# A change to a kernel

A Trainium2 kernel in raw Bass for eight cores. Each change is traced through the code before it is run; then its result is given, and at the end why.

## The reference

~~~python
import math
import jax, jax.numpy as jnp
from jax import lax
import numpy as np
D_MODEL = 1024
BATCH = 16
SEQ = 2048
DEPTH = 1
N_META = 16
D_MIX = D_MODEL
C_CONV = D_MIX // 2
CONV_GROUPS = 8
CONV_WIDTH = 31
GLA_V = D_MIX - C_CONV
GLA_HEADS = 4
GLA_DV = GLA_V // GLA_HEADS
GLA_DK = GLA_DV // 2
GLA_K = GLA_HEADS * GLA_DK
GATE_RANK = 16
GATE_TAU = 16.0
CHUNK = 64
META_PAD = CHUNK - N_META
D_FF = int(math.ceil(D_MODEL * 8 / 3 / 256) * 256)
RMS_EPS = 1e-6
LN_EPS = 1e-5
IN_SPLITS = [C_CONV, C_CONV, GLA_K, GLA_K, GLA_V, GLA_V, GATE_RANK]
D_IN = sum(IN_SPLITS)
kernel_name = "hymba_conformer_conv_gla_hybrid"
def rms_norm(x, g):
    xf = x.astype(jnp.float32)
    y = xf * lax.rsqrt(jnp.mean(xf * xf, axis=-1, keepdims=True) + RMS_EPS)
    return (y * g.astype(jnp.float32)).astype(x.dtype)
def conv_group(u_val, u_gate, conv_w, conv_b, ln_g, ln_b):
    v = u_val * jax.nn.sigmoid(u_gate)
    y = lax.conv_general_dilated(
        v, conv_w[:, None, :].astype(v.dtype),
        window_strides=(1,), padding=((CONV_WIDTH - 1, 0),),
        dimension_numbers=("NWC", "WIO", "NWC"),
        feature_group_count=C_CONV) + conv_b
    yf = y.astype(jnp.float32)
    mu = jnp.mean(yf, axis=-1, keepdims=True)
    var = jnp.mean(jnp.square(yf - mu), axis=-1, keepdims=True)
    yf = (yf - mu) * lax.rsqrt(var + LN_EPS) * ln_g.astype(jnp.float32) + ln_b.astype(jnp.float32)
    return jax.nn.silu(yf).astype(u_val.dtype)
def _to_chunks(t, d):
    b, lp, _ = t.shape
    return t.reshape(b, lp // CHUNK, CHUNK, GLA_HEADS, d).transpose(0, 1, 3, 2, 4)
def gla_group(q, k, v, g, gate_lr, w_gate2, gate_b, norm_g):
    dt = q.dtype
    bsz, seq_len, _ = q.shape
    f = lambda t: t.astype(jnp.float32)
    log_a = jax.nn.log_sigmoid(f(gate_lr) @ f(w_gate2) + f(gate_b)) / GATE_TAU
    pad = lambda t: jnp.pad(f(t), ((0, 0), (META_PAD, 0), (0, 0)))
    qc = _to_chunks(pad(q), GLA_DK) * (GLA_DK ** -0.5)
    kc = _to_chunks(pad(k), GLA_DK)
    vc = _to_chunks(pad(v), GLA_DV)
    bc = jnp.cumsum(_to_chunks(pad(log_a), GLA_DK), axis=3)
    b_last = bc[:, :, :, -1:, :]
    q_in = qc * jnp.exp(bc)
    k_in = kc * jnp.exp(-bc)
    causal = jnp.tril(jnp.ones((CHUNK, CHUNK), dtype=bool))
    scores = jnp.einsum("bnhid,bnhjd->bnhij", q_in, k_in)
    scores = jnp.where(causal, scores, 0.0)
    o_intra = jnp.einsum("bnhij,bnhje->bnhie", scores, vc)
    kv = jnp.einsum("bnhjd,bnhje->bnhde", kc * jnp.exp(b_last - bc), vc)
    decay = jnp.exp(b_last[:, :, :, 0, :])
    def step(state, inp):
        dec, kv_n = inp
        return dec[..., None] * state + kv_n, state
    s0 = jnp.zeros((bsz, GLA_HEADS, GLA_DK, GLA_DV), jnp.float32)
    _, s_prev = lax.scan(step, s0, (decay.swapaxes(0, 1), kv.swapaxes(0, 1)))
    s_prev = s_prev.swapaxes(0, 1)
    o_inter = jnp.einsum("bnhid,bnhde->bnhie", q_in, s_prev)
    o = (o_intra + o_inter).transpose(0, 1, 3, 2, 4).reshape(bsz, -1, GLA_HEADS, GLA_DV)[:, META_PAD:]
    o = o * lax.rsqrt(jnp.mean(o * o, axis=-1, keepdims=True) + RMS_EPS) * f(norm_g)
    o = o * jax.nn.silu(f(g)).reshape(bsz, seq_len, GLA_HEADS, GLA_DV)
    return o.reshape(bsz, seq_len, GLA_V).astype(dt)
def swiglu(x, w_gate, w_up, w_down):
    return (jax.nn.silu(x @ w_gate) * (x @ w_up)) @ w_down
def setup_inputs(seed: int = 0) -> dict:
    key = jax.random.key(seed)
    ks = jax.random.split(key, 20)
    n = lambda k, shape, s: jax.random.normal(k, shape, jnp.float32) * s
    return {
        "x": n(ks[0], (BATCH, SEQ, D_MODEL), 1.0),
        "meta_tokens": n(ks[1], (N_META, D_MODEL), 1.0),
        "norm_mix_g": 1.0 + n(ks[2], (DEPTH, D_MODEL), 0.02),
        "w_in": n(ks[3], (DEPTH, D_MODEL, D_IN), D_MODEL ** -0.5),
        "conv_w": n(ks[4], (DEPTH, CONV_WIDTH, C_CONV), CONV_WIDTH ** -0.5),
        "conv_b": n(ks[5], (DEPTH, C_CONV), 0.02),
        "conv_ln_g": 1.0 + n(ks[6], (DEPTH, C_CONV), 0.02),
        "conv_ln_b": n(ks[7], (DEPTH, C_CONV), 0.02),
        "gla_w_gate2": n(ks[8], (DEPTH, GATE_RANK, GLA_K), GATE_RANK ** -0.5),
        "gla_gate_b": n(ks[9], (DEPTH, GLA_K), 0.1),
        "gla_norm_g": 1.0 + n(ks[10], (DEPTH, GLA_DV), 0.02),
        "w_out": n(ks[11], (DEPTH, D_MIX, D_MODEL), D_MIX ** -0.5),
        "norm_ffn_g": 1.0 + n(ks[12], (DEPTH, D_MODEL), 0.02),
        "w_ffn_gate": n(ks[13], (DEPTH, D_MODEL, D_FF), D_MODEL ** -0.5),
        "w_ffn_up": n(ks[14], (DEPTH, D_MODEL, D_FF), D_MODEL ** -0.5),
        "w_ffn_down": n(ks[15], (DEPTH, D_FF, D_MODEL), D_FF ** -0.5),
        "norm_final_g": 1.0 + n(ks[16], (D_MODEL,), 0.02),
    }
def reference(x, meta_tokens, norm_mix_g, w_in, conv_w, conv_b, conv_ln_g, conv_ln_b,
              gla_w_gate2, gla_gate_b, gla_norm_g, w_out, norm_ffn_g, w_ffn_gate,
              w_ffn_up, w_ffn_down, norm_final_g):
    bsz = x.shape[0]
    meta = jnp.broadcast_to(meta_tokens[None].astype(x.dtype), (bsz, N_META, D_MODEL))
    h = jnp.concatenate([meta, x], axis=1)
    split_idx = list(np.cumsum(IN_SPLITS)[:-1])
    for l in range(DEPTH):
        u = rms_norm(h, norm_mix_g[l]) @ w_in[l]
        c_val, c_gate, q, k, v, g, gate_lr = jnp.split(u, split_idx, axis=-1)
        y_conv = conv_group(c_val, c_gate, conv_w[l], conv_b[l], conv_ln_g[l], conv_ln_b[l])
        y_gla = gla_group(q, k, v, g, gate_lr, gla_w_gate2[l], gla_gate_b[l], gla_norm_g[l])
        h = h + jnp.concatenate([y_conv, y_gla], axis=-1) @ w_out[l]
        h = h + swiglu(rms_norm(h, norm_ffn_g[l]), w_ffn_gate[l], w_ffn_up[l], w_ffn_down[l])
    y = rms_norm(h, norm_final_g)
    return y[:, N_META:]
~~~

## The kernel

This version passes the check below. Parts that the changes do not touch are left out, as marked.

~~~python
import contextlib
import heapq
import numpy as np
import concourse.bass as bass
import concourse.mybir as mybir
from concourse.bass_utils import run_bass_kernel_spmd
F32 = mybir.dt.float32
BF16 = mybir.dt.bfloat16
I32 = mybir.dt.int32
AF = mybir.ActivationFunctionType
ALU = mybir.AluOpType
AX = mybir.AxisListType
D = 1024
KC = 8
# ... lines 15 to 17 left out
NJ = 22
T = 512
NT = 4
NTAP = 31
N_CORES = 8
RMS_EPS = 1e-6
LN_EPS = 1e-5
NWM, NWF = 4, 4
NW = NWM + NWF
DMA_RATE = 320e3
# ... lines 28 to 30 left out
class Buf:
    def __init__(self, name, psum=False):
        self.name = name
        self.lw = None
        self.rd = []
        self.psum = psum
# ... lines 37 to 41 left out
        self.fn = fn
# ... lines 43 to 46 left out
        self.dkey = dkey
# ... lines 48 to 52 left out
        self.nbytes = 0
# ... lines 54 to 81 left out
class Prog:
    ENGS = ("pe", "act", "dve", "pool", "sp")
# ... lines 84 to 86 left out
        self.all = []
        self.rank = 0.0
    def add(self, eng, fn, R=(), W=(), dkey=None, after=()):
        op = Op(eng, fn, dkey is not None, dkey)
        deps = {}
        for b in R:
            if b.lw is not None:
                deps[id(b.lw)] = b.lw
            if b.psum:
                for r in b.rd:
                    if r.eng != eng:
                        deps[id(r)] = r
        for b in W:
            if b.lw is not None:
                deps[id(b.lw)] = b.lw
            for r in b.rd:
                deps[id(r)] = r
        for a in after:
            deps[id(a)] = a
        deps.pop(id(op), None)
        op.deps = list(deps.values())
        for b in R:
            b.rd.append(op)
        for b in W:
            b.lw = op
            b.rd = []
        if op.dma:
            self.dcount[dkey] = self.dcount.get(dkey, 0) + 16
            op.dval = self.dcount[dkey]
        op.rank = (self.rank, len(self.all))
        m = Meter(eng)
        if fn is not None:
            fn(m)
        op.cost, op.nbytes = m.cost, m.nbytes
        self.all.append(op)
        return op
    def schedule(self):
        for o in self.all:
            o.users, o.left, o.ready = [], len(o.deps), 0.0
        for o in self.all:
            for d in o.deps:
                d.users.append(o)
# ... lines 129 to 135 stand in the diff
                heapq.heappush(pend[o.eng], (0.0, o.rank, o))
        n = 0
        while n < len(self.all):
# ... lines 139 to 151 left out
                heapq.heappush(avail[e], (k, o))
# ... lines 153 to 160 stand in the diff
                if last_pool is not None and last_pool not in o.deps:
                    o.deps.append(last_pool)
                last_pool = o
            self.ops[e].append(o)
# ... lines 165 to 187 left out
    def emit(self, eng_name, eng, esem, dsem):
        seen = {}
        for b in self.ops[eng_name]:
            waits = {}
            for a in b.deps:
                if not self._needs_wait(a, b):
                    continue
                if a.dma:
                    s, v = dsem[a.dkey], (self.dcount[a.dkey] if a.dkey.startswith("const") else a.dval)
# ... lines 197 to 209 left out
            if b.dma:
                ins.then_inc(dsem[b.dkey], 16)
            elif b.sig:
                ins.then_inc(esem[eng_name], 1)
def merge(main, side, f0, f1):
    mt = sum(c for c, _ in main)
    st_ = sum(c for c, _ in side)
    out, done, i = [], 0.0, 0
    sdone = 0.0
    for c, fn in main:
        while i < len(side) and mt and done / mt >= f0 + (f1 - f0) * sdone / st_:
            out.append(side[i][1])
            sdone += side[i][0]
            i += 1
        out.append(fn)
        done += c
    out.extend(fn for _, fn in side[i:])
    return out
def build_program(nseq, seqlen):
# ... lines 229 to 249 left out
    with es:
# ... lines 251 to 253 left out
        xn_tm = [sb(f"xn_tm{i}", [128, D], BF16) for i in range(2)]
        xT = sb("xT", [128, KC, T], BF16)
        x2T = sb("x2T", [128, KC, T], BF16)
        yT = sb("yT", [128, KC, T], BF16)
# ... lines 258 to 261 left out
        csb = sb("csb", [128, 2, T])
# ... lines 263 to 266 left out
        k_tm = sb("k_tm", [128, NT, 2, 128], BF16)
# ... lines 268 to 281 left out
        stf = sb("stf", [128, 6, NT])
        sto = sb("sto", [128, 2, 6, 8])
        wring = [sb(f"wring{i}", [128, 2048], BF16) for i in range(NW)]
        gmix = sb("gmix", [128, D])
        gffn = sb("gffn", [128, D])
        gfin = sb("gfin", [128, D])
        wcv = sb("wcv", [128, 4, 4, 8, 32], BF16)
        ident = sb("ident", [128, 128], BF16)
# ... lines 290 to 309 left out
        convw4 = carve(8, 1, F32)[:, 0:128].rearrange("p (c g a) -> p c g a", c=4, g=4)
# ... lines 311 to 318 stand in the diff
        ysq = [rep[:, 2, c, 0:512] for c in range(4)]
        vflat = vT[:].rearrange("p c n -> p (c n)")
        ps = [es.enter_context(nc.psum_tensor(f"ps{i}", [128, 512], F32)) for i in range(8)]
        def build(wseq):
            P = Prog()
            Bh = [[Buf(f"h{s_}_{t}") for t in range(NT)] for s_ in range(2)]
            Bxn = [Buf(f"xn{i}") for i in range(3)]
            Bst = [Buf(f"st{i}") for i in range(2 * NT)]
            Bstf = Buf("stf")
            Bsto = [Buf(f"sto{i}") for i in range(2)]
            BxT = [Buf(f"xT{t}") for t in range(NT)]
            Bx2T = [Buf(f"x2T{t}") for t in range(NT)]
            ByTc = [Buf(f"yTc{c}") for c in range(4)]
            ByTg = [Buf(f"yTg{t}") for t in range(NT)]
# ... lines 333 to 335 left out
            Brep = [[Buf(f"rep{c}_{i}") for i in range(16)] for c in range(4)]
            Bycv = [Buf(f"ycv{c}") for c in range(4)]
            Bysq = [Buf(f"ysq{c}") for c in range(4)]
            Bsp = [Buf(f"sp{hp}") for hp in range(2)]
            Bcs = Buf("cs")
            Bmid = Buf("mid")
            Bemid = Buf("emid")
            Bq = [Buf(f"q{hp}") for hp in range(2)]
            Bk = [Buf(f"k{hp}") for hp in range(2)]
            Bktm = Buf("ktm")
# ... lines 346 to 355 left out
            Bact = [Buf(f"act{j}") for j in range(NJ)]
# ... lines 357 to 363 stand in the diff
            Bps = [Buf(f"ps{i}", psum=True) for i in range(8)]
            Bc = Buf("const")
            rr = {}
            def nxt(kind, n):
                i = rr.get(kind, 0)
                rr[kind] = (i + 1) % n
                return i
# ... lines 371 to 375 left out
            def mtm():
                i = nxt("mt", 4)
                return mtmp[i], Bmt[i]
            def ftm():
# ... lines 380 to 387 stand in the diff
            def slot_of(r, n):
                if r == 0:
                    return FIRST[n] if n < NF else LATER[0][(n - NF) % 4]
# ... lines 391 to 462 left out
            cload(wg2[:], wg2_d)
# ... lines 464 to 470 stand in the diff
            P.add("pool", lambda e: e.affine_select(out=mask[:], in_=mask[:], pattern=[[1, 128]],
                                                    compare_op=ALU.is_ge, fill=0.0, base=0,
                                                    channel_multiplier=-1), R=[Bmk], W=[Bmk])
            Bident = Buf("ident")
# ... lines 475 to 499 left out
            Bwcv = Buf("wcv")
            def build_wcv():
                P.add("dve", lambda e: e.tensor_tensor(
                    out=wcv[:].rearrange("p c g a n -> p (c g a) n"),
# ... lines 504 to 556 stand in the diff
                    ins = None
                    for kc in range(KC):
                        ins = e.matmul(pt_ap, lhsT=lhs(kc), rhs=rhs(kc), start=(kc == 0), stop=(kc == KC - 1))
                    return ins
                return f
            def mixer(hs, row0, first, meta, load, front=False):
                units = []
                keys = []
                def unit(cost, key="a"):
                    def deco(fn):
                        units.append((cost, fn))
                        keys.append(key)
                        return fn
                    return deco
                xni, xm = {}, []
                @unit(0.1)
                def _():
                    if load:
# ... lines 575 to 590 stand in the diff
                            for B_ in ByTc:
# ... lines 592 to 597 stand in the diff
                            if t == 0:
                                wt_g["v"] = wget(W_V, W_V + 1)
                            v_tile(xT, [BxT[t]], slice(t * 128, (t + 1) * 128), v_tm[:, t, :], Bvtm[t])
                if meta:
# ... lines 602 to 635 left out
                for c in range(4):
                    wt = {}
                    @unit(3.5)
                    def _(c=c):
# ... lines 640 to 643 left out
                        wv3 = wv[:].rearrange("p (k n) -> p k n", k=KC)
# ... lines 645 to 650 stand in the diff
                            P.add("act", lambda e, pg=pg, th=th, n=n: e.activation(out=th[:, 0:n], in_=pg[:, 0:n], func=AF.Tanh,
                                                                                  scale=0.5), R=[Bpg], W=[Bth])
                            pv, Bpv = mps()
                            P.add("pe", mm8(pv[:, 0:n], lambda kc: wv3[:, kc, cs], lambda kc, src=src: src[:, kc, :]),
# ... lines 655 to 665 left out
                        if c == 3 or (meta and c == 1):
                            cs_ = list(range(c - 1 if meta else 0, c + 1))
                            n0, ln = cs_[0] * 546, (len(cs_) - 1) * 546 + 540
                            for s_ in range(4):
                                for g in range(4):
                                    P.add("sp", lambda e, s_=s_, g=g: e.dma_start(
                                        out=rep[s_ * 32:(s_ + 1) * 32, g].rearrange("p c n -> p (c n)")[:, n0:n0 + ln],
                                        in_=vflat[g * 32:(g + 1) * 32, n0 + 2 + s_:n0 + 2 + s_ + ln]),
                                        R=[b_[k] for k in cs_ for b_ in (BvT, Bhist, Bycv, Bysq)],
                                        W=[Brep[k][g * 4 + s_] for k in cs_], dkey=f"rep{int(meta)}{c}_{s_}_{g}", after=lnread)
                        if c == 3:
# ... lines 677 to 683 stand in the diff
                            decay(spb[:], Bsp, csb[:], Bcs, NT)
                            decay(m_spb, [Bact[3]], m_csb, Bact[4], 1)
                wt_g = {}
                if not meta:
# ... lines 688 to 731 left out
                for c in range(4):
                    @unit(2.0, "conv")
                    def _(c=c):
                        if meta and c == 0:
                            build_wcv()
                        pcv, Bpcv = mps()
                        def mmconv(e):
                            ins = None
                            for a in range(8):
                                for g in range(4):
# ... lines 742 to 748 stand in the diff
                              R=[Bpcv, Bc] + Brep[c], W=[Bysq[c]])
                        if c:
                            if c == 1:
                                stt["sum"] = mtm()
# ... lines 753 to 757 left out
                def _():
# ... lines 759 to 774 left out
                    if not meta:
                        P.add("act", lambda e: e.activation(out=spb[:], in_=spb[:], func=AF.Ln, bias=1.0), R=Bsp, W=Bsp)
                    P.add("act", lambda e: e.activation(out=rs[:], in_=rs[:], func=AF.Ln, bias=LN_EPS), R=[Brs_], W=[Brs_])
                    P.add("act", lambda e: e.activation(out=rs[:], in_=rs[:], func=AF.Exp, scale=-0.5), R=[Brs_], W=[Brs_])
                    stt["mu"], stt["rs"] = (mu, Bmu), (rs, Brs_)
# ... lines 780 to 786 stand in the diff
                        wk3 = wk[:].rearrange("p (k n) -> p k n", k=KC)
                        for hp in range(2):
                            pk, Bpk = mps()
                            P.add("pe", mm8(pk[:, 0:128], lambda kc, hp=hp: wk3[:, kc, hp * 128:(hp + 1) * 128],
# ... lines 791 to 814 left out
                        P.add("pe", mmkv, R=[Bact[6], Bact[7]], W=[Bpkv])
                        for hp in range(2):
                            P.add("dve", lambda e, hp=hp: e.tensor_scalar(
# ... lines 818 to 824 stand in the diff
                    (wk, Bwk), = wt_g["k"]
# ... lines 826 to 839 stand in the diff
                    for hp in range(2):
                        pq, Bpq = mps()
                        P.add("pe", mm8(pq[:], lambda kc, hp=hp: wq3[:, kc, hp * 128:(hp + 1) * 128], lambda kc: xT[:, kc, :]),
                              R=[Bwq] + BxT, W=[Bpq])
                        P.add("dve", lambda e, pq=pq, hp=hp: e.scalar_tensor_tensor(
                            out=q_in[:, hp, :], in0=pq[:], scalar=0.125, in1=csb[:, hp, :], op0=ALU.mult, op1=ALU.mult),
                            R=[Bpq, Bcs], W=[Bq[hp]])
# ... lines 847 to 859 stand in the diff
                    y = ycv[c]
                    en = "dve" if meta and c < 2 else "pool"
                    P.add(en, lambda e: e.tensor_tensor(out=y, in0=y, in1=v2(mu[:]), op=ALU.subtract), R=[Bycv[c], Bmu], W=[Bycv[c]])
                    P.add(en, lambda e: e.tensor_tensor(out=y, in0=y, in1=v2(rs[:]), op=ALU.mult), R=[Bycv[c], Brs_], W=[Bycv[c]])
                    th, Bth = mtm_ln(c)
                    P.add("act", lambda e: e.activation(out=v2(th[:]), in_=y, func=AF.Tanh, scale=cvec[:, 1, c:c + 1],
                                                        bias=cvec[:, 2, c:c + 1]), R=[Bycv[c], Bc], W=[Bth])
                    P.add("act", lambda e: e.activation(out=y, in_=y, func=AF.Identity, scale=cvec[:, 1, c:c + 1],
                                                        bias=cvec[:, 2, c:c + 1]), R=[Bycv[c], Bc], W=[Bycv[c]])
                    if c == 0:
                        lnread[:] = []
                    lnread.append(P.add("dve", lambda e: e.scalar_tensor_tensor(
                        out=v2(yT[:, c, :]), in0=v2(th[:]), scalar=1.0, in1=y, op0=ALU.add, op1=ALU.mult),
                        R=[Bth, Bycv[c]], W=[ByTc[c]]))
                def mtm_ln(c):
                    while True:
# ... lines 876 to 882 stand in the diff
                    def ktr(e):
                        ins = None
                        for t in range(NT):
                            for hp in range(2):
# ... lines 887 to 893 stand in the diff
                    pss = [mps(), mps()]
                    def mmsc(e):
                        ins = None
                        for tt in range(2):
# ... lines 898 to 905 left out
                    scv = scb[pr][:].rearrange("p t (a b) n -> p (t a) b n", b=2)
                    for hh in range(2):
                        P.add("dve", lambda e, hh=hh: e.tensor_tensor(
# ... lines 909 to 920 stand in the diff
                        ins = None
# ... lines 922 to 931 left out
                    for t in range(NT):
                        c_, n_ = (t + 1) % 2, t % 2
                        for hh in range(2):
                            rows = slice(hh * 64, (hh + 1) * 64)
                            P.add("pool", lambda e, t=t, hh=hh, rows=rows, c_=c_: e.tensor_tensor(
                                out=Rbd[rows, t, :, hh, :], in0=U[rows, c_, :, :],
                                in1=acf[rows, :, t].unsqueeze(2).to_broadcast([64, 2, 128]), op=ALU.mult),
                                R=[BU[c_], Bacf], W=[BR[t]])
                        for hp in range(2):
                            o = (t % 2) * 256 + hp * 128
# ... lines 942 to 948 stand in the diff
                        ln_apply(2)
                if meta:
                    @unit(0.5, "ln")
# ... lines 952 to 973 left out
                def o_tile(t):
# ... lines 975 to 985 left out
                        return ins
                    P.add("pe", mmo, R=Bq + [BR[t], Bsc[t // 2], Bvtm[t]], W=[Bpo])
                    pr, tt = t // 2, t % 2
                    ot[t] = (po, Bpo)
                    sq, Bsq = mtm()
                    v = [sto[:, pr, k, :] for k in range(6)]
                    P.add("act", lambda e: e.activation(out=sq[:], in_=po[:], func=AF.Square), R=[Bpo], W=[Bsq])
                    P.add("dve", lambda e: e.tensor_reduce(out=v[0][:, 4 * tt:4 * tt + 4], in_=sq[:].rearrange("p (a n) -> p a n", a=4),
# ... lines 994 to 1000 stand in the diff
                            hsl = slice(hd * 128, (hd + 1) * 128)
                            P.add("dve", lambda e, hd=hd, hsl=hsl, i=i, po_=po_, g_=g_: e.scalar_tensor_tensor(
                                out=y_tm[i][:, hsl], in0=po_[:, hsl], scalar=y[:, 4 * i + hd:4 * i + hd + 1], in1=g_[:, hsl],
                                op0=ALU.mult, op1=ALU.mult), R=[Bpo_, Bsto[pr], Bg_], W=[Bytm[i]])
                def y_tile(t):
                    i = t % 2
                    pt, Bpt = mps()
                    ptb = pt[:].bitcast(BF16)[:, 0:512].rearrange("p (a n) -> p a n", a=4)
# ... lines 1009 to 1040 left out
                for t in range(NT):
                    @unit(3.6, "late")
                    def _(t=t):
# ... lines 1044 to 1046 left out
                        for cb in range(2):
                            pt, Bpt = mps()
                            P.add("pe", mm8(pt[:], lambda kc: yT[:, kc, t * 128:(t + 1) * 128],
                                            lambda kc, cb=cb: ws[2 * cb + kc // 4][:, kc % 4, :]),
                                  R=[B_ for _, B_ in wt_g["o"][2 * cb:2 * cb + 2]] + [ByTg[t]] + ByTc, W=[Bpt])
                            hh_ = h[hs][t][:, cb * 512:(cb + 1) * 512]
                            P.add("dve", lambda e, hh_=hh_, pt=pt: e.tensor_tensor(out=hh_, in0=hh_, in1=pt[:], op=ALU.add),
                                  R=[Bpt, Bh[hs][t]], W=[Bh[hs][t]])
                        if t == NT - 1:
# ... lines 1056 to 1068 stand in the diff
                wt = {}
                for j in range(NJ):
                    def gu(j=j):
# ... lines 1072 to 1083 left out
                        P.add("dve", lambda e: e.scalar_tensor_tensor(out=th[:], in0=th[:], scalar=1.0, in1=pg[:], op0=ALU.add,
                                                                      op1=ALU.mult), R=[Bpg, Bth], W=[Bth])
                        P.add("dve", lambda e: e.scalar_tensor_tensor(out=actT[:, j, :], in0=th[:], scalar=0.5, in1=pu[:],
                                                                      op0=ALU.mult, op1=ALU.mult), R=[Bpu, Bth], W=[Bact[j]])
                        if j % 2 == 1:
# ... lines 1089 to 1095 stand in the diff
                    for s_ in range(6):
# ... lines 1097 to 1115 left out
                def tail(t):
# ... lines 1117 to 1131 left out
                    ht, Bht = h[hs][t], Bh[hs][t]
                    hh_, stt = ht[:, 512:1024], stn[:, t, :]
                    P.add("dve", lambda e: e.tensor_tensor(out=hh_, in0=hh_, in1=ps[t][:], op=ALU.add), R=[Bps[t], Bht], W=[Bht])
                    i = nxt("xn", 2)
                    P.add("act", lambda e: e.activation(out=xn_tm[i][:, 0:512], in_=hh_, func=AF.Square, accum_out=stt[:, 0:1]),
# ... lines 1137 to 1143 stand in the diff
                        P.add("dve", lambda e, cs=cs: e.scalar_tensor_tensor(out=ht[:, cs], in0=ht[:, cs], scalar=y, in1=gfin[:, cs],
                                                                             op0=ALU.mult, op1=ALU.mult),
                              R=[Bht, Bst[t], Bgain[id(gfin)]], W=[Bo])
# ... lines 1147 to 1155 left out
                def final():
                    for t in range(NT):
                        i = nxt("xn", 2)
# ... lines 1159 to 1165 stand in the diff
                                                                                  op0=ALU.mult, op1=ALU.mult),
                              R=[Bht, Bstf, Bgain[id(gfin)]], W=[Bht])
                        P.add("pool", lambda e, t=t, ht=ht: e.dma_start(out=out[orow0 + t * 128:orow0 + (t + 1) * 128, :], in_=ht[:]),
# ... lines 1169 to 1173 left out
            pace, lnread = [], []
# ... lines 1175 to 1183 stand in the diff
                f = ffn(b % 2, blocks[b][0], b == nb - 1)
# ... lines 1185 to 1191 stand in the diff
                mode[0] = md
                fn()
# ... lines 1194 to 1196 left out
        _, wseq = build(None)
        P, _ = build(wseq)
        nc.model_us = P.schedule()
        P.finalize()
        esem = {e: es.enter_context(nc.semaphore(f"sem_{e}")) for e in Prog.ENGS}
# ... lines 1202 to 1265 left out
    bsz, seqlen, _ = x.shape
# ... lines 1267 to 1272 left out
~~~

## The check

Each version is built for the chip and then run in the instruction-level simulator with its race detector on. The run must end, and the outputs must be finite and agree with the reference within bounds. A version can fail by a data race, a semaphore race, a deadlock, NaN or inf, wrong values, a read of memory that it has not written, or a refusal by the build. The simulator fills memory that was never written with NaN and refuses most reads of bytes that still belong to an earlier tile.

## Change 1, to the kernel above

~~~diff
--- before.py
+++ after.py
@@ -129,7 +129,7 @@
         pend = {e: [] for e in self.ENGS}
         avail = {e: [] for e in self.ENGS}
         free = {e: 0.0 for e in self.ENGS}
-        dma_free = 0.0
+        dma_free = {e: 0.0 for e in self.ENGS}
         last_pool = None
         for o in self.all:
             if not o.left:
@@ -153,8 +153,8 @@
             _, o = heapq.heappop(avail[e])
             free[e] = t + o.cost + 0.01
             if o.dma:
-                dma_free = max(dma_free, free[e]) + o.nbytes / DMA_RATE
-                end = dma_free + (5.0 if e == "pool" else 3.0)
+                dma_free[e] = max(dma_free[e], free[e]) + o.nbytes / DMA_RATE
+                end = dma_free[e] + (5.0 if e == "pool" else 3.0)
             else:
                 end = free[e]
             if e == "pool" and o.fn is not None and not o.dma:
@@ -311,8 +311,8 @@
         identf = carve(9, 1, F32)[:, 0:128]
         pre = yT[:, 0:4, :].rearrange("p a n -> p (a n)").bitcast(F32)
         whome = [w_[:] for w_ in wring]
-        whome += [x2T[:, 4 * i:4 * i + 4, :].rearrange("p a n -> p (a n)") for i in range(2)]
-        whome += [h[1][t][:].bitcast(BF16) for t in range(NT)]
+        whome += [yT[:, 4:8, :].rearrange("p a n -> p (a n)")]
+        whome += [h[1][t][:].bitcast(BF16) for t in range(2)]
         whome += [actT[:, 10 + 4 * i:14 + 4 * i, :].rearrange("p a n -> p (a n)") for i in range(3)]
         whome += [gfin[:].bitcast(BF16)]
         ycv = [rep[:, 0:2, c, 0:512].bitcast(F32) for c in range(4)]
@@ -357,7 +357,9 @@
             Bft = [Buf(f"ft{i}") for i in range(3)]
             Bmt = [Buf(f"mt{i}") for i in range(4)]
             Bgfin = Buf("gl")
-            Bw = [Buf(f"w{i}") for i in range(NW + 2)] + Bh[1] + [Buf(f"wa{i}") for i in range(3)] + [Bgfin]
+            Bw = [Buf(f"w{i}") for i in range(NW + 1)] + Bh[1][0:2] + [Buf(f"wa{i}") for i in range(3)] + [Bgfin]
+            x2f = x2T[:].rearrange("p k n -> p (k n)")
+            stage = [(x2f[:, t * D:(t + 1) * D], Buf(f"stage{t}")) for t in range(NT)]
             Bpre = Buf("pre")
             Bfin = []
             Bwsc = [Buf(f"wsc{i}") for i in range(N_WT)]
@@ -380,8 +382,8 @@
                 i = nxt("ft", 2)
                 return ftmp[i], Bft[i]
             order, stored, loaded, uses = ([], []), set(), [0, 0], {}
-            FIRST = (10, 11, 4, 5, 6, 7, 12, 13, 8, 9, 0, 1, 2, 3)
-            EXTRA = (14, 15, 16, 17)
+            FIRST = (9, 10, 4, 5, 6, 7, 8, 11, 12, 13, 0, 1, 2, 3)
+            EXTRA = (14, 11, 12, 13)
             LATER = ((4, 5, 6, 7), (0, 1, 2, 3))
             NF, NX = len(FIRST), len(EXTRA)
             DONE = (*range(10), *range(14, 20), *range(10, 14))
@@ -464,7 +466,7 @@
             cload(convw4[:], convw4_d)
             cload(wgl[:], wglp_d, eng="pool")
             if wseq is not None:
-                for i, sl in enumerate(FIRST + EXTRA):
+                for i, sl in enumerate(FIRST + EXTRA[:1]):
                     wissue(sl, after=[x0[0 if i < 2 else 3]])
             Bmk = Bc2(0)
             P.add("pool", lambda e: e.memset(mask[:], 1.0), W=[Bmk])
@@ -504,53 +506,59 @@
                     in0=convw4[:].rearrange("p c g a -> p (c g a)").unsqueeze(2).to_broadcast([128, 128, 32]),
                     in1=id4[:].unsqueeze(1).to_broadcast([128, 128, 32]), op=ALU.mult),
                     R=[Bc], W=[Bwcv, Bact[8], Bact[9]])
-            def newton_col(stt, Bst_, scale, eps):
-                a, y, b, t_ = stt[:, 1:2], stt[:, 2:3], stt[:, 3:4], stt[:, 4:5]
-                P.add("dve", lambda e: e.tensor_scalar(out=a, in0=stt[:, 0:1], scalar1=scale, scalar2=eps,
+            def rsq_col(stt, Bst_, scale, eps):
+                a, y, t_ = stt[:, 1:2], stt[:, 2:3], stt[:, 3:4]
+                P.add("dve", lambda e: e.tensor_scalar(out=a, in0=stt[:, 0:1], scalar1=256.0 * scale, scalar2=256.0 * eps,
                                                        op0=ALU.mult, op1=ALU.add), R=[Bst_], W=[Bst_])
                 P.add("dve", lambda e: e.tensor_scalar(out=y.bitcast(I32), in0=a.bitcast(I32), scalar1=-0.5,
                                                        scalar2=RSQRT_MAGIC, op0=ALU.mult, op1=ALU.add), R=[Bst_], W=[Bst_])
-                P.add("dve", lambda e: e.tensor_scalar(out=b, in0=a, scalar1=-0.5, scalar2=None, op0=ALU.mult),
-                      R=[Bst_], W=[Bst_])
-                for _ in range(2):
-                    P.add("dve", lambda e: e.scalar_tensor_tensor(out=t_, in0=y, scalar=b, in1=y, op0=ALU.mult,
+                for k in (3.0, 12.0):
+                    P.add("dve", lambda e: e.scalar_tensor_tensor(out=t_, in0=y, scalar=a, in1=y, op0=ALU.mult,
                                                                   op1=ALU.mult), R=[Bst_], W=[Bst_])
-                    P.add("dve", lambda e: e.scalar_tensor_tensor(out=y, in0=t_, scalar=1.5, in1=y, op0=ALU.add,
-                                                                  op1=ALU.mult), R=[Bst_], W=[Bst_])
+                    P.add("dve", lambda e, k=k: e.scalar_tensor_tensor(out=y, in0=t_, scalar=k, in1=y, op0=ALU.subtract,
+                                                                       op1=ALU.mult), R=[Bst_], W=[Bst_])
                 return y
-            def newton_row(v, B_, scale, eps):
-                a, y, b, t_ = v[1], v[2], v[3], v[4]
-                P.add("dve", lambda e: e.tensor_scalar(out=a, in0=v[0], scalar1=scale, scalar2=eps,
+            def rsq_row(v, B_, scale, eps):
+                a, y, t_ = v[1], v[2], v[3]
+                P.add("dve", lambda e: e.tensor_scalar(out=a, in0=v[0], scalar1=256.0 * scale, scalar2=256.0 * eps,
                                                        op0=ALU.mult, op1=ALU.add), R=[B_], W=[B_])
                 P.add("dve", lambda e: e.tensor_scalar(out=y.bitcast(I32), in0=a.bitcast(I32), scalar1=-0.5,
                                                        scalar2=RSQRT_MAGIC, op0=ALU.mult, op1=ALU.add), R=[B_], W=[B_])
-                P.add("dve", lambda e: e.tensor_scalar(out=b, in0=a, scalar1=-0.5, scalar2=None, op0=ALU.mult),
-                      R=[B_], W=[B_])
-                for _ in range(2):
+                for k in (3.0, 12.0):
                     P.add("dve", lambda e: e.tensor_tensor(out=t_, in0=y, in1=y, op=ALU.mult), R=[B_], W=[B_])
-                    P.add("dve", lambda e: e.tensor_tensor(out=t_, in0=t_, in1=b, op=ALU.mult), R=[B_], W=[B_])
-                    P.add("dve", lambda e: e.scalar_tensor_tensor(out=y, in0=t_, scalar=1.5, in1=y, op0=ALU.add,
-                                                                  op1=ALU.mult), R=[B_], W=[B_])
+                    P.add("dve", lambda e: e.tensor_tensor(out=t_, in0=t_, in1=a, op=ALU.mult), R=[B_], W=[B_])
+                    P.add("dve", lambda e, k=k: e.scalar_tensor_tensor(out=y, in0=t_, scalar=k, in1=y, op0=ALU.subtract,
+                                                                       op1=ALU.mult), R=[B_], W=[B_])
                 return y
-            def norm(ht, Bht, gt, slot):
-                i = nxt("xn", 2)
+            def norm(ht, Bht, gt, slot, dst=None, table=False):
+                if dst is None:
+                    i = nxt("xn", 2)
+                    dst = (xn_tm[i][:], Bxn[i])
+                xn, Bx = dst
                 stt, Bs_ = stn[:, slot, :], Bst[slot]
-                P.add("act", lambda e: e.activation(out=xn_tm[i][:], in_=ht[:], func=AF.Square, accum_out=stt[:, 0:1]),
-                      R=[Bht], W=[Bxn[i], Bs_])
-                y = newton_col(stt, Bs_, 1.0 / D, RMS_EPS)
-                P.add("dve", lambda e: e.scalar_tensor_tensor(out=xn_tm[i][:], in0=ht[:], scalar=y, in1=gt[:],
+                P.add("act", lambda e: e.activation(out=xn, in_=ht[:], func=AF.Square, accum_out=stt[:, 0:1]),
+                      R=[Bht], W=[Bx, Bs_])
+                if table:
+                    y = stt[:, 1:2]
+                    P.add("act", lambda e: e.activation(out=y, in_=stt[:, 0:1], func=AF.Ln, scale=1.0 / D, bias=RMS_EPS),
+                          R=[Bs_], W=[Bs_])
+                    P.add("act", lambda e: e.activation(out=y, in_=y, func=AF.Exp, scale=-0.5), R=[Bs_], W=[Bs_])
+                else:
+                    y = rsq_col(stt, Bs_, 1.0 / D, RMS_EPS)
+                P.add("dve", lambda e: e.scalar_tensor_tensor(out=xn, in0=ht[:], scalar=y, in1=gt[:],
                                                               op0=ALU.mult, op1=ALU.mult),
-                      R=[Bht, Bs_, Bgain[id(gt)]], W=[Bxn[i]])
-                return i
-            def transp(i, dst, Bdst):
+                      R=[Bht, Bs_, Bgain[id(gt)]], W=[Bx])
+                return dst
+            def transp(src, dst, Bdst):
+                xn, Bx = src
                 pt, Bpt = mps()
                 ptb = pt[:].bitcast(BF16).rearrange("p (k n) -> p k n", k=KC)
                 def tr(e):
                     ins = None
                     for kc in range(KC):
-                        ins = e.transpose(out=ptb[:, kc, :], in_=xn_tm[i][:, kc * 128:(kc + 1) * 128], identity=ident[:])
+                        ins = e.transpose(out=ptb[:, kc, :], in_=xn[:, kc * 128:(kc + 1) * 128], identity=ident[:])
                     return ins
-                P.add("pe", tr, R=[Bxn[i], Bident], W=[Bpt])
+                P.add("pe", tr, R=[Bx, Bident], W=[Bpt])
                 P.add("act", lambda e: e.activation(out=dst, in_=ptb, func=AF.Copy), R=[Bpt], W=[Bdst])
             def mm8(pt_ap, lhs, rhs):
                 def f(e):
@@ -575,16 +583,19 @@
                         for t in range(NT):
                             P.add("sp" if front else "pool", lambda e, t=t: e.dma_start(
                                 out=h[hs][t][:], in_=xin[row0 + t * 128:row0 + (t + 1) * 128, :]),
-                                W=[Bh[hs][t]], dkey=f"x1_{t}" if front else f"h{hs}_{t}", after=pace if front else ())
+                                W=[Bh[hs][t]], dkey=f"x1_{t}" if front else f"h{hs}_{t}", after=[P.all[pace[0]]] if front else ())
                     if first and not meta:
                         P.add("pool", lambda e: e.tensor_copy(out=U[:, 1], in_=S0[:]), R=[BS0], W=[BU[1]])
                         P.add("dve", lambda e: e.memset(clast[:], 1.0), W=[Bcl])
                         P.add("pool", lambda e: e.tensor_copy(out=vT[:, :, 0:32], in_=hist0[:]), R=[Bhist0], W=Bhist)
-                    xni[0] = norm(h[hs][0], Bh[hs][0], gmix, 0)
+                    for t in range(NT if front else 1):
+                        xni[t] = norm(h[hs][t], Bh[hs][t], gmix, t, stage[t] if front else None)
                 for t in range(NT):
                     @unit(0.6)
                     def _(t=t):
-                        if t + 1 < NT:
+                        if front:
+                            pass
+                        elif t + 1 < NT:
                             xni[t + 1] = norm(h[hs][t + 1], Bh[hs][t + 1], gmix, t + 1)
                         elif meta:
                             xni["m"] = norm(pre, Bpre, gmix, 4)
@@ -592,6 +603,9 @@
                                 B_.rd += Bpre.rd
                             xm.append(P.all[-1])
                         transp(xni[t], xT[:, :, t * 128:(t + 1) * 128], BxT[t])
+                        if front:
+                            for B_ in Bx2T:
+                                B_.rd.append(P.all[-2])
                     if meta:
                         @unit(1.8)
                         def _(t=t):
@@ -645,6 +659,7 @@
                         cs = slice((c % 2) * 128, (c % 2) * 128 + 128)
                         for nm, src, Bsrc, n in streams:
                             pg, Bpg = mps()
+                            pace[:] = pace or [len(P.all)]
                             P.add("pe", mm8(pg[:, 0:n], lambda kc: wg3[:, kc, cs], lambda kc, src=src: src[:, kc, :]),
                                   R=[Bwg] + list(Bsrc), W=[Bpg])
                             th, Bth = (spb[:, c % 2, :], Bsp[c % 2]) if front else mtm()
@@ -677,7 +692,7 @@
                             P.add("pool", lambda e: e.tensor_copy(out=hist0[:], in_=vT[:, :, 0:32]), R=Bhist, W=[Bhist0]) if meta else None
                             P.add("pool", lambda e: e.tensor_copy(out=vT[:, :, 0:32], in_=vT[:, :, T:T + 32]), R=BvT, W=Bhist)
                     if meta and c == 1:
-                        @unit(0.5)
+                        @unit(0.5, "dec")
                         def _():
                             P.add("act", lambda e: e.activation(out=m_spb, in_=m_spb, func=AF.Ln, bias=1.0), R=[Bact[3]], W=[Bact[3]])
                             P.add("act", lambda e: e.activation(out=spb[:], in_=spb[:], func=AF.Ln, bias=1.0), R=Bsp, W=Bsp)
@@ -742,7 +757,7 @@
                                     ins = e.matmul(pcv[g * 32:(g + 1) * 32, :], lhsT=wcv[:, c, g, a, :],
                                                    rhs=rep[:, g, c, 4 * a:4 * a + T], start=(a == 0), stop=(a == 7))
                             return ins
-                        P.add("pe", mmconv, R=Brep[c] + [Bwcv], W=[Bpcv], after=[stt["g"]] if meta else ())
+                        P.add("pe", mmconv, R=Brep[c] + [Bwcv], W=[Bpcv])
                         P.add("act", lambda e: e.activation(out=ycv[c], in_=v2(pcv[:]), func=AF.Identity, bias=cvec[:, 0, c:c + 1]),
                               R=[Bpcv, Bc] + Brep[c], W=[Bycv[c]])
                         P.add("act", lambda e: e.activation(out=ysq[c], in_=pcv[:], func=AF.Square, bias=cvec[:, 0, c:c + 1]),
@@ -780,7 +795,7 @@
                     if not meta:
                         decay(spb[:], Bsp, csb[:], Bcs, NT)
                 if meta:
-                    @unit(3.0)
+                    @unit(3.0, "mk")
                     def _():
                         wt_g["k"] = wget(W_K)
                         (wk, Bwk), = wt_g["k"]
@@ -818,7 +833,7 @@
                                 out=U[:, 1, hp, :], in0=pkv[:, hp * 128:(hp + 1) * 128], scalar1=m_csb[:, hp, 127:128], scalar2=None,
                                 op0=ALU.mult), R=[Bpkv, Bact[4]], W=[BU[1]])
                         P.add("pool", lambda e: e.tensor_copy(out=S0[:], in_=U[:, 1]), R=[BU[1]], W=[BS0])
-                @unit(3.5)
+                @unit(3.5, "k")
                 def _():
                     if "k" not in wt_g:
                         wt_g["k"] = wget(W_K)
@@ -826,14 +841,12 @@
                     wk3 = wk[:].rearrange("p (k n) -> p k n", k=KC)
                     for hp in range(2):
                         pk, Bpk = mps()
-                        kop = P.add("pe", mm8(pk[:], lambda kc, hp=hp: wk3[:, kc, hp * 128:(hp + 1) * 128], lambda kc: xT[:, kc, :]),
+                        P.add("pe", mm8(pk[:], lambda kc, hp=hp: wk3[:, kc, hp * 128:(hp + 1) * 128], lambda kc: xT[:, kc, :]),
                               R=[Bwk] + BxT, W=[Bpk])
                         P.add("dve", lambda e, pk=pk, hp=hp: e.tensor_tensor(out=k_in[:, hp, :], in0=pk[:], in1=spb[:, hp, :],
                                                                             op=ALU.mult), R=[Bpk] + Bsp, W=[Bk[hp]])
-                        if meta:
-                            pace[:] = [kop]
                     wdone(0, 1)
-                @unit(3.5)
+                @unit(3.5, "q")
                 def _():
                     (wq, Bwq), = wget(W_Q)
                     wq3 = wq[:].rearrange("p (k n) -> p k n", k=KC)
@@ -847,13 +860,13 @@
                     wdone(0, 1)
                 if meta:
                     for t in range(NT):
-                        @unit(1.8)
+                        @unit(1.8, "g")
                         def _(t=t):
                             gate_tile(t)
                             if t == NT - 1:
                                 wt_g["o"] = wget(*range(W_O, W_O + 4))
-                                for B_ in Bx2T:
-                                    B_.rd += Bw[NW].rd + Bw[NW + 1].rd
+                                for B_ in ByTg:
+                                    B_.rd += Bw[NW].rd
                 def ln_apply(c):
                     mu, Bmu = stt["mu"]
                     rs, Brs_ = stt["rs"]
@@ -876,7 +889,7 @@
                         t_, B_ = mtm()
                         if t_ is not stt["mu"][0] and t_ is not stt["rs"][0]:
                             return t_, B_
-                @unit(0.6)
+                @unit(0.6, "kt")
                 def _():
                     pt, Bpt = mps()
                     ptb = pt[:].bitcast(BF16).rearrange("p (t a n) -> p t a n", t=NT, a=2)
@@ -887,7 +900,10 @@
                                 ins = e.transpose(out=ptb[:, t, hp, :], in_=k_in[:, hp, t * 128:(t + 1) * 128], identity=ident[:])
                         return ins
                     P.add("pe", ktr, R=Bk + [Bident], W=[Bpt])
-                    P.add("dve", lambda e: e.tensor_copy(out=k_tm[:], in_=ptb), R=[Bpt], W=[Bktm])
+                    if meta:
+                        P.add("act", lambda e: e.activation(out=k_tm[:], in_=ptb, func=AF.Copy), R=[Bpt], W=[Bktm])
+                    else:
+                        P.add("dve", lambda e: e.tensor_copy(out=k_tm[:], in_=ptb), R=[Bpt], W=[Bktm])
                     if not meta:
                         ln_apply(0)
                 def scores(pr):
@@ -909,12 +925,12 @@
                             out=scv[:, :, hh, :], in0=pss[hh][0][:].rearrange("p (a n) -> p a n", a=4),
                             in1=mask[:].unsqueeze(1).to_broadcast([128, 4, 128]), op=ALU.mult),
                             R=[pss[hh][1], Bc], W=[Bsc[pr]])
-                @unit(0.8)
+                @unit(0.8, "s0")
                 def _():
                     scores(0)
                     if not meta:
                         ln_apply(1)
-                @unit(1.4)
+                @unit(1.4, "kv")
                 def _():
                     pkv = [mps(), mps()]
                     def mmkv(e):
@@ -942,7 +958,7 @@
                             P.add("dve", lambda e, t=t, hp=hp, o=o, c_=c_, n_=n_: e.scalar_tensor_tensor(
                                 out=U[:, n_, hp, :], in0=U[:, c_, hp, :], scalar=acf[:, hp, t:t + 1], in1=pkv[t // 2][0][:, o:o + 128],
                                 op0=ALU.mult, op1=ALU.add), R=[BU[c_], Bacf, pkv[t // 2][1]], W=[BU[n_]])
-                @unit(0.8)
+                @unit(0.8, "s1")
                 def _():
                     scores(1)
                     if not meta:
@@ -994,7 +1010,7 @@
                                                            axis=AX.X, op=ALU.add), R=[Bsq], W=[Bsto[pr]])
                     if tt == 0:
                         return
-                    y = newton_row(v, Bsto[pr], 1.0 / 128, RMS_EPS)
+                    y = rsq_row(v, Bsto[pr], 1.0 / 128, RMS_EPS)
                     for i in range(2):
                         (po_, Bpo_), (g_, Bg_) = ot[t - 1 + i], gbuf(t - 1 + i)
                         for hd in range(4):
@@ -1056,13 +1072,14 @@
                             wdone(0, 4)
                         if t >= 2:
                             transp(xni2[t - 2], x2T[:, :, (t - 2) * 128:(t - 1) * 128], Bx2T[t - 2])
-                        xni2[t] = norm(h[hs][t], Bh[hs][t], gffn, t)
+                        xni2[t] = norm(h[hs][t], Bh[hs][t], gffn, t, table=meta)
                 for t in (2, 3):
                     @unit(0.6, "late")
                     def _(t=t):
                         transp(xni2[t], x2T[:, :, t * 128:(t + 1) * 128], Bx2T[t])
                 if meta:
-                    return {k: [fn for (_, fn), k_ in zip(units, keys) if k_ == k] for k in ("a", "o", "conv", "stat", "ln", "late")}
+                    return {k: [fn for (_, fn), k_ in zip(units, keys) if k_ == k]
+                            for k in ("a", "dec", "mk", "k", "q", "g", "kt", "s0", "kv", "s1", "o", "conv", "stat", "ln", "late")}
                 return units
             def ffn(hs, orow0, last):
                 units = []
@@ -1089,7 +1106,7 @@
                             wdone(1, 2)
                         if orow0 == 0 and j == 3:
                             for k in range(12):
-                                Bact[10 + k].rd += Bw[14 + k // 4].rd
+                                Bact[10 + k].rd += Bw[11 + k // 4].rd
                             gload(gfin, g_fin_d, "gl")
                     units.append((3.45, gu))
                 for cb in range(1 if last else 2):
@@ -1137,7 +1154,7 @@
                           R=[Bht], W=[Bxn[i], Bst[t]])
                     P.add("dve", lambda e: e.tensor_tensor(out=stt[:, 0:1], in0=stt[:, 0:1], in1=stt[:, 5:6], op=ALU.add),
                           R=[Bst[t]], W=[Bst[t]])
-                    y = newton_col(stt, Bst[t], 1.0 / D, RMS_EPS)
+                    y = rsq_col(stt, Bst[t], 1.0 / D, RMS_EPS)
                     for cb in range(2):
                         cs = slice(cb * 512, cb * 512 + 512)
                         Bo = Buf("o")
@@ -1159,7 +1176,7 @@
                         P.add("act", lambda e, t=t, i=i: e.activation(out=xn_tm[i][:], in_=h[hs][t][:], func=AF.Square,
                                                                       accum_out=stf[:, 0, t:t + 1]),
                               R=[Bh[hs][t]], W=[Bxn[i], Bstf])
-                    y = newton_row([stf[:, k, :] for k in range(6)], Bstf, 1.0 / D, RMS_EPS)
+                    y = rsq_row([stf[:, k, :] for k in range(6)], Bstf, 1.0 / D, RMS_EPS)
                     for t in range(NT):
                         ht, Bht = h[hs][t], Bh[hs][t]
                         P.add("dve", lambda e, t=t, ht=ht: e.scalar_tensor_tensor(out=ht[:], in0=ht[:], scalar=y[:, t:t + 1], in1=gfin[:],
@@ -1175,9 +1192,15 @@
             m0 = mixer(0, blocks[0][0], True, True, False)
             m1 = mixer(1, blocks[1][0], blocks[1][1], False, True, front=True)
             f1 = [fn for _, fn in m1]
-            plan = [("all", 0, fn) for fn in m0["a"] + m0["o"] + m0["conv"]]
-            plan += [("two", 1e3, fn) for fn in f1[:8]]
-            plan += [("six", 0, fn) for fn in m0["stat"] + m0["ln"]]
+            plan = []
+            for k in ("a", "dec", "mk", "k", "q"):
+                plan += [("all", 0, fn) for fn in m0[k]]
+            plan += [("two", 1e3, fn) for fn in f1[0:1]]
+            for k in ("kt", "s0", "kv", "s1", "g", "conv"):
+                plan += [("all", 0, fn) for fn in m0[k]]
+            plan += [("two", 1e3, fn) for fn in f1[1:8]]
+            for k in ("o", "stat", "ln"):
+                plan += [("six", 0, fn) for fn in m0[k]]
             plan += [("two", 1e3, fn) for fn in f1[8:14]]
             plan += [("six", 0, fn) for fn in m0["late"]]
             for b in range(nb):
@@ -1185,7 +1208,7 @@
                 m = []
                 if b + 1 < nb:
                     m = m1[14:] if b == 0 else mixer((b + 1) % 2, blocks[b + 1][0], blocks[b + 1][1], False, True)
-                steps = merge(f, m, 0.15, 0.93) if m else [fn for _, fn in f]
+                steps = merge(f, m, 0.15 if b else 0.0, 0.93) if m else [fn for _, fn in f]
                 plan += [("mix", 2e3, fn) for fn in steps]
             for i, (md, off, fn) in enumerate(plan):
                 P.rank = off + i
~~~

### Trace

1. The hunks in order.
   - `dma_free` becomes one time per engine, in the schedule model only.
   - `whome` and `Bw` get new homes: 8 is `yT[:, 4:8]`, 9 and 10 are `h[1][0:2]`, 11 to 13 are `actT` 10 to 21, 14 is `gfin`. `stage` is laid over `x2T`.
   - `FIRST` and `EXTRA` are renumbered, and only `EXTRA[:1]` is issued early.
   - `rsq_col` and `rsq_row` replace the Newton helpers. `norm` and `transp` pass a (tile, Buf) pair, with an optional Ln/Exp path.
   - The front unit loads after `P.all[pace[0]]` and runs four norms at once. `Bx2T` gains readers, and `pace` is set at the first gate matmul.
   - `after=[stt["g"]]` leaves the conv matmul, units get new keys, and `ByTg` inherits the readers of `Bw[NW]`.
   - `k_tm` is copied by ACT in meta, and `Bact[10 + k]` inherits from `Bw[11 + k // 4]`.
   - `plan` is reordered, and `merge` starts at 0.0 for block 0.

2. Model times. `dma_free[e]` changes issue order only. Each `add` records its dependencies in trace order, and `emit` waits on them. The trace order therefore decides which value a reader gets.

3. Slot counts. `whome` has 8+1+2+3+1 = 15 entries. `Bw` has NW + 1 = 9, then 2, 3 and 1, also 15, in the same order. `FIRST` has 14 entries: by the wgets, V takes 9 and 10, conv 4 to 7, K 8, Q 11, G 12 and 13, O 0 to 3. Do the `h[1]` loads overwrite live weights? `Bh[1][0:2]` are the same Buf objects as slots 9 and 10, and V is read in group "a" before `f1[0]`. This closes on the shared Buf.

4. Slot 8 against `yT`. The K weight lies in chunks 4 to 7, and `pre` uses chunks 0 to 3. The last "g" unit adds `Bw[NW].rd` to every `ByTg`. Groups "mk" and "k" come before "g", and "o" comes after, so the readers exist by then and precede the overwrite.

5. Slots 11 to 13 reused for FFN weights. A rewrite goes through the same `Bw` entry as Q and G. At j = 3, `Bact[10 + k].rd` receives `Bw[11 + k // 4].rd`: k = 0 gives 11, k = 11 gives 13, before act chunk 10 is written. The bodies of `wissue` and `wdone` are left out, so the late issue of these tiles is not judged.

6. Stage. `x2f` has 4096 columns and t = 3 takes 3072 to 4095. In `transp` the last two ops are the PE transposes and the ACT copy, so `P.all[-2]` is the reader of the stage. It enters all `Bx2T` in `f1[1:5]`, before the "late" units write `x2T`.

7. Pace. `pace[:] = pace or [len(P.all)]` runs just before the matmul's `add`, so the index names that matmul. Group "a" sets it before `f1[0]` reads it.

8. The rsqrt scale. With a = 256x, the seed is near 1/(16·sqrt(x)). The first trip, (a·y² − 3)·y, is −2 times a Newton step. The second has t = 4z and gives (4z − 12)(−2y') = 8y'(3 − z), 16 times the Newton step. The result is 1/sqrt(x), positive.

9. The ACT copy of `k_tm` reads PSUM as bf16 and writes SBUF. The Trainium skill, on PSUM, allows ScalarE reads of any dtype, so the operand is legal.

10. The removed `after` on conv. `mmconv` still lists `Brep[c]`, `Bwcv` and `Bpcv`, whose writers are recorded. Its data order is intact.

11. Reordering, value by value. `f1[0]` now precedes "kt" to "conv". `U[:, 1]` would be copied from `S0`, which "mk" has just made equal to it, so that copy is harmless even if it happens. The front conv units write `spb`, whose meta reader "k" is already traced.

12. Values held in rotating tiles. Conv unit c = 1 runs `stt["sum"] = mtm()`, and `mtm` cycles four tiles by `nxt("mt", 4)`. Can anything take that tile before "stat"? In the old plan the order was `m0["a"] + m0["o"] + m0["conv"]`, then `f1[:8]`, then "stat". The front units between them avoid the ring: `th, Bth = (spb..., Bsp...) if front else mtm()`. So nothing printed between conv and stat took an `mtm` tile.

13. The new order is "conv", `f1[1:8]`, "o", "stat", "ln". Each `o_tile(t)` runs `sq, Bsq = mtm()` and an ACT Square of `po` into it. Say sum holds index i. If c = 1 makes no further call, t = 0 takes i+1, t = 1 i+2, t = 2 i+3, and t = 3 returns to i. With further calls the return is earlier. Four successive calls cover all four tiles for any i.

14. Does a Buf protect it? The Square writes `Bmt[i]` after the last traced conv reader or writer, and sets `lw` to itself. A later read in "stat" depends on the Square, orderly and without a race, and receives o². `mtm_ln` skips only the mu and rs tiles, inside "ln".

15. Does "stat" still need sum? Lines 753 to 757 and the stat body 759 to 774 are left out. The sum, added up in units c = 1 to 3, is complete only in the last conv unit, and the few lines left there hold the additions. The old `spb` detour fits this lifetime. The remaining doubt is whether an unseen line consumes it earlier.

16. Size of the error. q and k are near unit variance, so a score is about 1. The decay of about 0.05 per token in the log lets roughly ten squared terms add, so o² is near 10. Summed over 128 partitions and divided by 512, mu is about 2.5. The conv output has a variance of about 0.3. A variance formed from the `ysq` mean minus mu² is about 0.3 − 6, negative. Then `activation(out=rs[:], in_=rs[:], func=AF.Ln, bias=LN_EPS)` takes Ln of a negative number, which is NaN. A clamp in the left-out lines would instead leave finite wrong values.

17. Weighing. Slots, stage, pace and rsqrt close. The sum tile overwritten between "conv" and "stat" follows from trace order on every schedule, with no race to report. The forecast is NaN at the layer-norm Ln, with finite wrong values as the lesser alternative.

Verdict before the run: it produces NaN or inf (chance of passing: 15 in 100).

### Result

The version produced NaN or inf.

~~~text
NonfiniteError: dt.float32@mtmp2_set:[[512, 128], [1, 512]]_acted has 65536 nan elements, 100%
~~~

## Trying a fix

Steps 12 to 16 found it: "o" cycles `mtm` over the sum before "stat". The message's `mtmp2`, 65536 elements (128 by 512), likely is `rs` after Ln. Placing "o" before "conv" restores the lifetime and, unlike placing it last, keeps gate buffers short-lived.

~~~diff
--- before.py
+++ after.py
@@ -1197,8 +1197,8 @@
                 plan += [("all", 0, fn) for fn in m0[k]]
             plan += [("two", 1e3, fn) for fn in f1[0:1]]
-            for k in ("kt", "s0", "kv", "s1", "g", "conv"):
+            for k in ("kt", "s0", "kv", "s1", "g", "o", "conv"):
                 plan += [("all", 0, fn) for fn in m0[k]]
             plan += [("two", 1e3, fn) for fn in f1[1:8]]
-            for k in ("o", "stat", "ln"):
+            for k in ("stat", "ln"):
                 plan += [("six", 0, fn) for fn in m0[k]]
             plan += [("two", 1e3, fn) for fn in f1[8:14]]
~~~

Between "conv" and "stat" only `f1[1:8]` remains, which the earlier plan also had there and which uses `spb` instead of the ring. "o" still follows its gates, scores and state, and runs with all banks as before. No storage is added, and no weight request is added or reordered. The remaining risk is a second fault hidden by the NaN, in the left-out weight issue or in the early front loads and stage tiles. Chance of passing: 77 in 100.

The patched version passed the check.

The pass confirms that tracing "o" before "conv" is enough, so no second fault that the check catches is left in the patched version. The patch also moves "o" ahead of `f1[1:8]` and into mode "all", so the pass alone does not separate these from the move ahead of "conv"; the ring count in step 13 does. It does not show which activation wrote `mtmp2`; the try's `rs` is a reading of left-out lines. The patched version was not run on a chip. The patch cures the lifetime. It gives up one part of the new plan: tracing "o" in mode "six" after `f1[1:8]`. Tracing "o" last, after "ln", is a place that no run tested.

## Why change 1 failed

The deciding rule comes from the code: a Buf orders the accesses of a rotating tile but does not keep its value alive. `add` makes each overwrite wait for the earlier accesses and then hands the later reader the new writer. Before the change only the trace order protected the sum: all four `o_tile` calls came before conv unit c = 1 took its tile.

A chip would be harmed too, because the recorded order itself puts foreign data into the sum.

The trace in hindsight. The forecast was right, and step 13 decided it: four calls on a four-tile ring reach the sum for any index. Step 12 correctly names what protected the old plan: no printed unit between conv and stat drew from the ring. That the "o" units make the four `o_tile` calls is itself read from left-out lines. Step 11 is wrong that a copy of `S0` in `f1[0]` would be harmless even if it happened: group "kv" is traced after it and leaves its own last state in `U[:, 1]`, so a block that starts a new sequence would begin from that state. The copy is traced only if block 1 has `first` set, and the list of blocks is left out; the patched version keeps this order and passes. Step 15 rested on left-out lines for when the sum is consumed, and step 16 on them for the variance formula and a possible clamp. The result, with the repair, bears out that the sum was still needed after "conv". Step 16's sizes are estimates, not run. Step 3's assignment of slots to weights and step 5's late loads also leaned on unprinted code; the patched version keeps both.

To carry over. When a change reorders units that share a rotating pool of tiles like that of `mtm`, count the pool calls between the unit that takes a long-lived tile and the unit that last reads it; automatic dependencies like those of `Buf` will order the overwrite but will not prevent it.
